# A change to a kernel

A Trainium2 kernel in raw Bass. Each change is traced through the code before it is run; then its result is given, and at the end why.

## The inputs

From the reference program:

~~~python
D_MODEL = 1024
BATCH = 1
SEQ = 256
DEPTH = 2
HEAD_DIM = 64
MOBA_HEADS = 8
MOBA_BLOCK = 256
MOBA_TOPK = 3
SB_HEADS = 8
MLA_HEADS = 8
MLA_Q_LORA = 256
MLA_KV_LORA = 128
MLA_NOPE = 64
MLA_ROPE = 32
MLA_V = 64
MLA_QK = MLA_NOPE + MLA_ROPE
ROPE_THETA = 500000.0
PARTIAL_ROT = HEAD_DIM // 4
Q_BLOCK = 128
D_FF = 2816
N_BRANCH = 3
BRANCH_W = 512
N_SUB = 3
EPS = 1e-6
MOBA_W = MOBA_HEADS * HEAD_DIM
SB_W = SB_HEADS * HEAD_DIM
SPLIT_1 = 3 * MOBA_W
SPLIT_2 = SPLIT_1 + 3 * SB_W
SPLIT_3 = SPLIT_2 + MLA_Q_LORA
SPLIT_4 = SPLIT_3 + MLA_KV_LORA
SPLIT_5 = SPLIT_4 + MLA_ROPE
N_IN = SPLIT_5 + N_BRANCH * D_MODEL
CHUNK = 64
N_MIXERS = 2
N_LAYERS_A = (DEPTH + 1) // 2
N_LAYERS_B = DEPTH // 2
A_HEADS = 8
A_HEAD_DIM = 64
A_V_DIM = 2 * A_HEAD_DIM
T5_BUCKETS = 32
T5_MAX_DIST = 1024
B_HEADS = 16
B_HEAD_DIM = D_MODEL // B_HEADS
LEFT_CHUNKS = 8
BAND = (LEFT_CHUNKS + 1) * CHUNK
MAX_REL = 256
N_EXPERTS = 16
N_GROUPS = 4
E_PER_GROUP = N_EXPERTS // N_GROUPS
TOPK_GROUPS = 1
def setup_inputs(seed=0):
    out = dict(first_inputs(seed))
    for name, value in second_inputs(seed + 1).items():
        if name != "x":
            out[name + "_2"] = value
    return out
def setup_inputs(seed=0):
    import zlib
    import numpy as np
    out = dict(_drawn_inputs(seed))
    spreads = {}
    factors = {'mla_q_norm': 3.23,
     'ada_b_2': 4.241,
     'norm_mix_g_2': 8.0,
     'norm_ffn_g_2': 3.979,
     't5_bias_2': 3.646,
     'a_q_gain_2': 8.0,
     'a_k_gain_2': 8.0,
     'a_lambda_2': 3.836,
     'a_subln_g_2': 8.0,
     'b_q_gain_2': 8.0,
     'b_k_gain_2': 8.0,
     'b_rel_bias_2': 8.0}
    for name, (base, spread) in spreads.items():
        noise = np.random.default_rng([zlib.crc32(name.encode()), seed]).standard_normal(out[name].shape)
        drawn = base * np.exp(spread * noise) if base else spread * noise
        out[name] = __import__('jax').numpy.asarray(drawn.astype(out[name].dtype))
    for name, factor in factors.items():
        out[name] = (out[name] * factor).astype(out[name].dtype)
    return out
~~~

## The kernel

This version passes the check below. Parts that the changes do not touch are left out, as marked.

~~~python
from contextlib import ExitStack
import math
import numpy as np
import concourse.bass as bass
from concourse import mybir
F32 = mybir.dt.float32
F32R = mybir.dt.float32r
ACT = mybir.ActivationFunctionType
ALU = mybir.AluOpType
AX = mybir.AxisListType.X
P = 128
S = 256
NT = S // P
D = 1024
KT = D // P
DEPTH = 2
FF = 2816
HD = 64
NH = 8
# ... lines 20 to 24 left out
EXP, EF = 16, 512
GROUPS = 4
# ... lines 27 to 30 left out
CW = 2048
SLOTS = 64
PAIRS = EXP // 2
STAGES = 6
# ... lines 35 to 37 left out
PARTS = 3
HEAD_CHUNKS = 16
NVEC = DEPTH * 9 + DEPTH * 6
SLICES = 3
UC = 2 * SLICES
UNITS = NVEC * KT // UC
# ... lines 44 to 46 left out
NSUB = DEPTH * 3 + DEPTH * 2
# ... lines 48 to 65 left out
    blocks, of = [("J", 1)], []
    for what in MIX_FILL:
# ... lines 68 to 76 left out
    at = {}
    def use(*what):
        at[what] = len(at)
# ... lines 80 to 84 left out
        for what in SLOT_TURNS.get(slot, []):
# ... lines 86 to 97 left out
        self.turns = {s: [] for s in range(slots)}
        for s, name, half in ((q_turns, "qT", 1), (k_turns, "kT", 1), (y_turns, "yT", 0)):
# ... lines 100 to 106 left out
        for what in [("yT", 1, 0), ("yT", 1, 1)]:
# ... lines 108 to 155 left out
    at = dict.fromkeys(kinds, 0)
    plan = []
    for step in steps:
# ... lines 159 to 190 left out
        for what in moe_extra(p):
# ... lines 192 to 210 left out
def staging_slots(plan):
    used, slots = [0] * RING, []
    first = [b["n"] for step, b in plan if step[0] == "ffn" and step[3]]
# ... lines 214 to 227 left out
def build(nc, wstream, ada_stream, c_in, xin, const_in, vec_in, bgate_in, lam_in, rbias_in, t5_in, rel_in, rw_in, out):
# ... lines 229 to 240 left out
    with ExitStack() as ctx:
        def sb(name, shape, dt=F32):
            return ctx.enter_context(nc.sbuf_tensor(name, shape, dt))
        def sem(name):
            return ctx.enter_context(nc.semaphore(name))
        stage = sb("stage", [P, STAGES, CW])
        w_at = nc.sbuf_base
        w_hi = sb("w_hi", [P, PARTS, CW], F32R)
        w_lo = sb("w_lo", [P, PARTS, CW], F32R)
# ... lines 250 to 253 left out
        hT_hi = sb("hT_hi", [P, KT, S], F32R)
        hT_lo = sb("hT_lo", [P, KT, S], F32R)
# ... lines 256 to 283 left out
        more = [z_mix[:].rearrange("p t c -> p (t c)")]
# ... lines 285 to 289 left out
        both = pair[:].rearrange("p a t c -> p a (t c)")
# ... lines 291 to 293 left out
        mod = sb("mod", [P, NVEC, KT])
# ... lines 295 to 317 left out
        gu = ctx.enter_context(nc.psum_tensor("gu", [P, 2, 512], F32))
# ... lines 319 to 323 left out
        chunk_ready = sem("chunk_ready")
        hi_ready = sem("hi_ready")
        pe_used = sem("pe_used")
# ... lines 327 to 369 left out
        ada_landed = [sem(f"ada_landed{q}") for q in range(SLICES)]
# ... lines 371 to 390 left out
        gate_out = sem("gate_out")
        gate_in = sem("gate_in")
        gate_rows = nc.dram_tensor("gate_rows", (NSUB, D), F32, kind="Internal").ap()
# ... lines 394 to 398 left out
        def moe_tile(n, n0):
# ... lines 400 to 405 left out
            return w_raw[:, e % 2, (n0 + e // 2) % PARTS, :]
# ... lines 407 to 424 left out
        def _(sp):
            def chunk(n, i=0, rounds=1):
                if not isinstance(i, int) or n >= STAGES:
                    past = any(0 <= n - n0 - 3 * MOE_BLOCKS < STAGES for n0 in moe_first)
                    sp.wait_ge(chunk_ready, n + 1 - (RING if past else STAGES) + STAGES * rounds * i)
                at = bass.ds(n + STAGES * rounds * i, 1)
                sp.dma_start(stage[:, n % STAGES, :], wstream[at].rearrange("a p c -> (a p) c")).then_inc(
                    landed[n % STAGES], 16)
            def ada_slice(unit, q, i=0):
                m = SLICES * unit + q
                if not isinstance(i, int) or m >= SLICES:
                    sp.wait_ge(slice_sum, m + 1 - SLICES + 2 * SLICES * i)
                at = bass.ds(m + 2 * SLICES * i, 1)
                sp.dma_start(ada_stage[:, q, :], ada_stream[at].rearrange("a p c -> (a p) c")).then_inc(
                    ada_landed[q], 16)
            def expert_chunk(n, n0):
                if n - n0 >= RING:
                    sp.wait_ge(chunk_ready, n + 1 - RING)
                elif n - n0 in EARLY:
                    sp.wait_ge(chunk_ready, n0 - HEAD_CHUNKS + STAGES)
                elif n - n0 >= STAGES:
                    sp.wait_ge(pe_used, n0 + PARTS)
                else:
                    sp.wait_ge(chunk_ready, n + 1 - STAGES)
                sp.dma_start(moe_tile(n, n0), wstream[n:n + 1].rearrange("a p c -> (a p) c")).then_inc(landed[slots[n][0]], 16)
            def gate_store(k):
                sp.wait_ge(gate_made, k + 1)
                sp.dma_start(gate_rows[k].rearrange("(c p) -> p c", p=P), mod[:, 3 * k + 2, :], allow_slow_non_contiguous=True).then_inc(gate_out, 16)
            def gate_spread(k):
                sp.wait_ge(gate_out, 16 * (k + 1))
                sp.dma_start(tok[:, 0, :], gate_rows[k].partition_broadcast(P)).then_inc(gate_in, 16)
            def stream(n, end):
                while n < end and any(0 <= n - n0 - 3 * MOE_BLOCKS < STAGES for n0 in moe_first):
                    chunk(n)
                    n += 1
                turns = (end - n) // STAGES
                if turns > 1:
                    with sp.Fori(0, turns) as i:
                        for s in range(STAGES):
                            chunk(n + s, i)
                    n += turns * STAGES
                for m in range(n, end):
                    chunk(m)
            n = 0
            for m in range((FIRST_UNITS + 1) * SLICES):
                while m == NORM_SLICES + SLICES and n < 8:
                    chunk(n)
                    n += 1
                ada_slice(m // SLICES, m % SLICES)
# ... lines 474 to 476 left out
            for k, n0 in dense_steps:
                stream(n, n0 + 8)
                if k:
                    sp.wait_ge(x_ready, NT * k)
                    for q in range(SLICES):
                        ada_slice(unit_base[k], q)
                stream(n0 + 8, n0 + 12)
                with sp.Fori(0, (FFN_UNITS - 1) // 2) as i:
                    for a in range(2):
                        for q in range(SLICES):
# ... lines 487 to 491 left out
                sp.wait_ge(tr_full, ffn_turns[k])
                gate_spread(k)
                if k in merged_turns:
                    n_out, turns = merged_turns[k]
# ... lines 496 to 498 left out
                    sp.wait_ge(tr_full, turns)
                    gate_spread(k + 1)
            for l, n0 in enumerate(moe_first):
# ... lines 502 to 509 left out
                sp.wait_ge(rs_req, head_means[k])
# ... lines 511 to 516 left out
                sp.wait_ge(tr_full, route_turns[k + 1])
# ... lines 518 to 522 left out
            sp.wait_ge(x_ready, NT * NSUB)
            sp.dma_start(out.rearrange("(t p) d -> p t d", p=P), x[:]).then_inc(st_out, 16)
            sp.wait_ge(st_out, 16)
        @block.gpsimd
        def _(pool):
# ... lines 528 to 530 left out
            def root(b, w, at=0, nth=0):
                nonlocal ups
                c = slice(at, at + w)
# ... lines 534 to 564 left out
        def _(act):
            ups = 0
            def hi(n, i=0, rounds=1):
                act.wait_ge(landed[slots[n][0]], 16 * (slots[n][1] + 1) + 16 * rounds * i)
                act.wait_ge(pe_used, n + 1 + STAGES * rounds * i)
                act.activation(w_hi[:, n % PARTS, :], stage[:, n % STAGES, :], ACT.Copy).then_inc(hi_ready, 1)
            def hi_half(n, h):
                if h == 0:
                    act.wait_ge(landed[slots[n][0]], 16 * (slots[n][1] + 1))
                    act.wait_ge(pe_used, n + 1)
# ... lines 575 to 616 left out
            def gated_square(b, k, t):
                if t:
                    act.wait_ge(pe_used, b["n"] + PARTS)
# ... lines 620 to 632 left out
            def ffn(b, nb, k):
                peeled, turns = block_order(nb)
# ... lines 635 to 644 left out
                def silu(g, i=0):
                    act.wait_ge(pe_used, n_b(g) + 1 + PARTS + STAGES * i)
                    if not isinstance(i, int) or g >= 1:
                        act.wait_ge(hid_ready, g0 + g + 2 * i)
                    act.activation(pair[:, 0], gu[:, :, 0:BLK], ACT.Silu).then_inc(sg_ready, 1)
                def n_b(g):
                    return n0 + 1 if g == 0 else n0 + 3 * g
                def turn_hi(g, u, i=0):
                    act.wait_ge(tr_full, u + 1 + 2 * i)
                    if not isinstance(i, int) or g >= 1:
                        act.wait_ge(pe_used, n0 + 3 * g + 1 + 1 + PARTS + STAGES * i)
# ... lines 656 to 671 left out
                act.wait_ge(pe_used, n0 + 1 + PARTS)
                act.activation(end_hi, tr[:, hidden_turn(b["u"], nb - 1) % 2, :], ACT.Copy).then_inc(th_ready, 1)
                ahead(n0 + 3 * nb)
            def moe(b, l):
                n0, u0 = b["n"], b["u"]
                end = n0 + 3 * MOE_BLOCKS
                def silu(p, j):
                    act.wait_ge(chunk_ready, moe_up_at(n0, p, j, 1, 1) + 1)
                    act.activation(both[:, j, 0:BLK], gu[:, j, 0:BLK], ACT.Silu).then_inc(sg_ready, 2)
# ... lines 681 to 704 left out
            def moe_dense(b):
                n0, g0, end = b["n"], b["hid"], b["n"] + 3 * MOE_BLOCKS
                l = moe_first.index(n0)
                def silu(g, i=0):
# ... lines 709 to 711 left out
                    act.activation(pair[:, 0], gu[:, :, 0:BLK], ACT.Silu).then_inc(sg_ready, 1)
# ... lines 713 to 724 left out
            def heads(b, hd):
# ... lines 726 to 729 left out
                def used(c):
                    act.wait_ge(pe_used, n0 + c + 1 + PARTS)
# ... lines 732 to 758 left out
                def y_high(half, r):
# ... lines 760 to 768 left out
                    act.activation(hT_hi[:, at:at + 2, :].rearrange("p a s -> p (a s)"), src, ACT.Copy).then_inc(th_ready, 1)
# ... lines 770 to 815 left out
            def two_maps(b):
                n0, m0, f0 = b["n"], b["hu"], b["fo"]
                def used(c):
                    act.wait_ge(pe_used, n0 + c + 1 + PARTS)
# ... lines 820 to 848 left out
                def copy(s_):
                    u = b["u"] + MAP_TR["turn", s_]
                    act.wait_ge(tr_full, u + 1)
                    act.wait_ge(tr_free, u + 2)
                    if s_ >= 2:
                        act.wait_ge(o_full, b["ov"] + s_ - 1)
                    act.activation(probT[:, s_ % 2, :], tr[:, u % 2, 0:384], ACT.Copy).then_inc(tr_free, 1)
# ... lines 856 to 931 left out
            def mixer(b, l):
# ... lines 933 to 936 left out
                def used(c):
                    act.wait_ge(pe_used, n0 + c + 1 + PARTS)
# ... lines 939 to 1058 left out
            for at, (step, b) in enumerate(plan):
# ... lines 1060 to 1117 left out
                elif kind == "route":
                    act.wait_ge(logits_made, step[1] + 1)
                    act.activation(logit_exp, gu[0:EXP, 1, 0:S], ACT.Exp, scale=-1.0).then_inc(th_ready, 1)
# ... lines 1121 to 1126 left out
        def _(dve):
# ... lines 1128 to 1141 left out
            def next_low(n, h):
                dve.wait_ge(hi_ready, n + 1) if h else dve.wait_ge(next_hi, 1)
                c = slice(h * D, (h + 1) * D)
                dve.tensor_tensor(w_lo[:, n % PARTS, c], stage[:, n % STAGES, c],
                                  w_hi[:, n % PARTS, c].bitcast(F32), ALU.subtract).then_inc(next_lo, 1)
# ... lines 1147 to 1191 left out
            def ada_bias(at, width, i=0):
                dve.wait_ge(slice_sum, (at + width) // 2 + 2 * SLICES * i)
# ... lines 1194 to 1222 left out
                own(dve.scalar_tensor_tensor(gate, gate, 1.0, vec[:, VEC["post"][0]:VEC["post"][0] + KT], ALU.add, ALU.mult))
# ... lines 1224 to 1232 left out
                    own(dve.scalar_tensor_tensor(gate, gate, 1.0, gain("post"), ALU.add, ALU.mult))
# ... lines 1234 to 1239 left out
            def ffn(b, k, nb):
                peeled, turns = block_order(nb)
                n0, g0, th0 = b["n"], b["hid"], b["th"]
                sg, hid = pair[:, 0], pair[:, 1]
                def silu(g, i=0):
                    dve.wait_ge(sg_ready, g0 + g + 1 + 2 * i)
                    dve.tensor_tensor(hid, sg, gu[:, :, BLK:2 * BLK], ALU.mult).then_inc(hid_ready, 1)
# ... lines 1247 to 1298 left out
            def moe(b, k, l):
                n0, th0 = b["n"], b["th"]
                u0 = b["u"]
                def take(what, dst):
                    u = u0 + MOE_TR[what]
                    dve.wait_ge(tr_full, u + 1)
                    dve.tensor_copy(dst, tr[:, u % 2, 0:dst.shape[-1]]).then_inc(tr_free, 1)
# ... lines 1306 to 1367 left out
            def rotate(x1, x2, cos, sin, w, o1=None, o2=None):
                shape = x1.shape[1:]
                def tmp(i):
                    v = rope_t[:, i, 0:w]
                    return v.rearrange("p (h f) -> p h f", h=shape[0]) if len(shape) == 2 else v
# ... lines 1373 to 1376 left out
                dve.tensor_tensor(x1 if o1 is None else o1, tmp(0), tmp(1), ALU.subtract)
                own(dve.tensor_tensor(x2 if o2 is None else o2, tmp(2), tmp(3), ALU.add))
            def heads(b, k, hd):
# ... lines 1380 to 1385 left out
                def by_head(i):
                    if i < 4:
                        at = 1024 * (i % 2) + 512 * (i // 2)
                        return proj[:, :, at:at + 512].rearrange("p t (h e) -> p t h e", e=HD), slice(16 * i, 16 * i + 16)
                    at = 512 * (i - 4)
                    return proj[:, :, at:at + 512].rearrange("p t (h e) -> p t h e", e=128), slice(8 * i - 32, 8 * i - 24)
                def mean(i):
                    v, c = by_head(i)
                    dve.wait_ge(sq_ready, b["sq"] + i + 1)
                    sq = tok[:, :, 512 * (i % 2):512 * (i % 2) + 512].rearrange("p t (h e) -> p t h e", e=v.shape[3])
                    dve.tensor_reduce(ss[:, c].rearrange("p (t h) -> p t h", t=NT), sq, AX, ALU.add).then_inc(rs_req, 1)
                def scale(i):
                    v, c = by_head(i)
                    dve.wait_ge(rs_done, b["req"] + i + 1)
                    f = rs[:, c].rearrange("p (t h) -> p t h", t=NT).unsqueeze(3).to_broadcast(list(v.shape))
                    dve.tensor_tensor(v, v, f, ALU.mult).then_inc(src_ready, 1)
                def take_turn(name, half, r):
                    src = turned(name, half, r)
                    at = 4 * half + 2 * r
                    if name == "yT":
                        i = 2 * half + r
                        if hd.which == "a":
                            row = tf[:, (b["tf"] + i) % 2, :]
                            dve.tensor_scalar(row, src, col("subln", 0), 0.8, ALU.mult, ALU.mult).then_inc(tf_ready, 1)
                            src = row
                        dve.wait_ge(th_ready, b["th"] + i + 1)
                        dve.tensor_tensor(flat(hT_lo[:, at:at + 2, :]), src, flat(hT_hi[:, at:at + 2, :]).bitcast(F32),
                                          ALU.subtract).then_inc(tr_free, 1)
                    elif name == "qT":
                        dve.tensor_scalar(flat(qk[:, at:at + 2, :]), src, col(hd.which + "_q", 0), HD ** -0.5,
                                          ALU.mult, ALU.mult).then_inc(tr_free, 1)
                    else:
                        dve.tensor_scalar(flat(qk[:, 8 + at:10 + at, :]), src, col(hd.which + "_k", 0), None,
                                          ALU.mult).then_inc(tr_free, 1)
# ... lines 1420 to 1453 left out
                def enter(s_):
                    if per == 2 and s_:
                        dve.wait_ge(a_ready, s_)
                    before = (0 if hd.which == "a" else 4) + s_ // 2 + 1
                    dve.wait_ge(bias_ld[s_ % 2], 16 * before)
# ... lines 1459 to 1467 left out
                take_turn("qT", 0, 0)
                take_turn("qT", 0, 1)
                scale(1)
                lo(n0 + 6)
                take_turn("kT", 0, 0)
                take_turn("kT", 0, 1)
                lo(n0 + 7)
                enter(0)
                if per == 2:
                    combine(0)
                for s_ in range(hd.slots):
                    early = hd.late != s_
                    if s_ >= 2:
                        emit(s_ - 2)
                    if early and s_ + 1 < hd.slots:
                        enter(s_ + 1)
                    for c, t in hd.fills.get(s_, []):
                        if t == 0:
                            lo(n0 + c + 2)
                    for i in hd.squares[s_]:
                        mean(i)
                    for what in hd.turns[s_]:
                        take_turn(*what)
                    if not early:
                        enter(s_ + 1)
                    turn_weights(s_)
                    if per == 2 and s_ + 1 < hd.slots:
                        combine(s_ + 1)
                    for i in hd.scales[s_]:
                        scale(i)
                emit(hd.slots - 2)
                emit(hd.slots - 1)
                lo(n0 + 15)
                if hd.which == "a":
                    mean(5)
                    scale(5)
                take_turn("yT", 1, 0)
                take_turn("yT", 1, 1)
            def two_maps(b):
# ... lines 1507 to 1512 left out
                def by_head(i):
# ... lines 1514 to 1518 left out
                    return proj[:, :, at:at + w].rearrange("p t (h e) -> p t h e", e=e), slice(c0, c0 + cols)
                def mean(i):
# ... lines 1521 to 1523 left out
                    sq = tok[:, :, to:to + w].rearrange("p t (h e) -> p t h e", e=v.shape[3])
                    dve.tensor_reduce(ss[:, c].rearrange("p (t h) -> p t h", t=NT), sq, AX, ALU.add).then_inc(rs_req, 1)
                def scale(i):
                    v, c = by_head(i)
                    dve.wait_ge(rs_done, b["req"] + i + 1)
                    f = rs[:, c].rearrange("p (t h) -> p t h", t=NT).unsqueeze(3).to_broadcast(list(v.shape))
# ... lines 1530 to 1542 left out
                def y_low(half, r):
                    at = 4 * half + 2 * r
                    dve.wait_ge(th_ready, b["th"] + 2 * half + r + 1)
                    dve.tensor_tensor(flat(hT_lo[:, at:at + 2, :]), tf[:, r, :], flat(hT_hi[:, at:at + 2, :]).bitcast(F32),
# ... lines 1547 to 1624 left out
            def mixer(b, l):
                n0, m0, f0 = b["n"], b["hu"], b["fo"]
                c0 = 6 * 512
                def copy_turn(what, dst):
                    u = b["u"] + MIX_TR[what]
                    dve.wait_ge(tr_full, u + 1)
                    dve.tensor_copy(dst, tr[0:dst.shape[0], u % 2, :]).then_inc(tr_free, 1)
# ... lines 1632 to 1726 left out
                def take_block(s_, t):
                    kind_, n, half = MIX_BLOCKS[FILL_BLOCK[s_]]
                    blk, c = FILL_BLOCK[s_], MIX_PRE + s_
                    dve.wait_ge(pe_used, n0 + c + 1 + PARTS) if t else dve.wait_ge(half_used, m0 + c - 3)
# ... lines 1731 to 1796 left out
            def residual(k, b, t, after=None):
# ... lines 1798 to 1801 left out
                for h in range(2):
# ... lines 1803 to 1809 left out
                    else:
                        dve.wait_ge(pe_used, b["n"] + PARTS)
# ... lines 1812 to 1827 left out
            for at, (step, b) in enumerate(plan):
                kind = step[0]
                if kind == "norm":
# ... lines 1831 to 1841 left out
                    def rest(r):
# ... lines 1843 to 1845 left out
                        dve.tensor_tensor(hT_lo[at], tf[:, (b["tf"] + r) % 2, :].rearrange("p (c s) -> p c s", c=4),
                                          hT_hi[at].bitcast(F32), ALU.subtract).then_inc(tr_free, 1)
# ... lines 1848 to 1912 left out
                elif kind == "route":
# ... lines 1914 to 1919 left out
                    def over(v, w):
                        return v.unsqueeze(2).to_broadcast([P, v.shape[1], w])
# ... lines 1922 to 1967 left out
        def _(pe):
            def mm3(dst, l_hi, l_lo, r_hi, r_lo, start, stop, signal=None):
                ins = pe.matmul(dst, l_hi, r_hi, start=start, stop=False, skip_group_check=True)
                if signal is not None:
                    ins.then_inc(signal, 1)
                pe.matmul(dst, l_hi, r_lo, start=False, stop=False, skip_group_check=True)
                return pe.matmul(dst, l_lo, r_hi, start=False, stop=stop, skip_group_check=True)
            def chunk_wait(n, i=0, rounds=1):
                pe.wait_ge(chunk_ready, n + 1 + STAGES * rounds * i)
# ... lines 1977 to 1984 left out
            def normed(b, part):
                def ready(t):
# ... lines 1987 to 1989 left out
                return ready
            def first_columns(b, dst, width=512):
                for t in range(NT):
                    for part in range(2):
                        r, n = 2 * t + part, b["n"] + part
                        s = n % PARTS
                        if t == 0:
                            chunk_wait(n)
                        pe.wait_ge(th_ready, b["th"] - 3 + r)
                        for k in range(4):
                            lhs = hT_hi[:, 4 * part + k, t * P:(t + 1) * P]
                            for w in (w_hi, w_lo):
                                pe.matmul(dst(t), lhs, w[:, s, k * 512:k * 512 + width], start=r % 2 == 0 and k == 0 and w is w_hi,
                                          stop=False, skip_group_check=True)
                        pe.wait_ge(tr_free, b["u"] - 1 + r)
                        for k in range(4):
                            ins = pe.matmul(dst(t), hT_lo[:, 4 * part + k, t * P:(t + 1) * P],
                                            w_hi[:, s, k * 512:k * 512 + width], start=False, stop=r % 2 == 1 and k == 3,
                                            skip_group_check=True)
                        if t:
                            ins.then_inc(pe_used, 1)
                        if t == 0:
                            norm_round(b["u"] - 4, b["tf"] - 4, 2 + part, b["src"] - 4)
            def columns(n, dst, k0, kts, first, last, width=512, src=(hT_hi, hT_lo), i=0, pitch=512, ready=None,
                        only=range(NT)):
                chunk_wait(n, i)
                s = n % PARTS
                for t in only:
                    if ready:
                        ready(t)
                    for k in range(kts):
                        c = slice(k * pitch, k * pitch + width)
                        lhs = [v[:, k0 + k, t * P:(t + 1) * P] for v in src]
                        ins = mm3(dst(t), lhs[0], lhs[1], w_hi[:, s, c], w_lo[:, s, c], first and k == 0, last and k == kts - 1)
                if t:
                    ins.then_inc(pe_used, 1)
            def last_rows(n, t, lhs):
                s = n % PARTS
                for h in range(2):
                    for k in range(2):
                        l_hi, l_lo = lhs(k, t)
                        c = slice(k * D + h * 512, k * D + (h + 1) * 512)
                        ins = mm3(acc[:, 2 * t + h, :], l_hi, l_lo, w_hi[:, s, c], w_lo[:, s, c], False, k == 1)
                    if t == 0:
                        ins.then_inc(half_done, 1)
                return ins
            def row_part(n, t, ks, lhs, last):
                s = n % PARTS
                for k in ks:
                    l_hi, l_lo = lhs(k, t)
                    for h in range(2):
                        c = slice(k * D + h * 512, k * D + (h + 1) * 512)
                        ins = mm3(acc[:, 2 * t + h, :], l_hi, l_lo, w_hi[:, s, c], w_lo[:, s, c], False, last and k == 1)
                return ins
            def rows(n, lhs, first, last, i=0, rounds=1):
                chunk_wait(n, i, rounds)
                s = n % PARTS
                for t in range(NT):
                    for k in range(2):
                        l_hi, l_lo = lhs(k, t)
                        for h in range(2):
                            c = slice(k * D + h * 512, k * D + (h + 1) * 512)
                            ins = mm3(acc[:, 2 * t + h, :], l_hi, l_lo, w_hi[:, s, c], w_lo[:, s, c],
                                      first and k == 0, last and k == 1)
                    if last and t == 0:
                        ins.then_inc(half_done, 1)
                ins.then_inc(pe_used, 1)
            def merged(r):
                return [tok[:, t, (2 * r + k) * P:(2 * r + k + 1) * P] for k in range(2) for t in range(NT)]
            def high_rows(n, lhs, turned):
                pe.wait_ge(th_ready, turned)
                chunk_wait(n)
                s = n % PARTS
                for t in range(NT):
                    for k in range(2):
                        for h in range(2):
                            c = slice(k * D + h * 512, k * D + (h + 1) * 512)
                            for w in (w_hi, w_lo):
                                pe.matmul(acc[:, 2 * t + h, :], lhs(k, t)[0], w[:, s, c], start=k == 0 and w is w_hi, stop=False,
                                          skip_group_check=True)
            def low_rows(n, lhs):
                s = n % PARTS
                for t in range(NT):
                    for k in range(2):
                        for h in range(2):
                            c = slice(k * D + h * 512, k * D + (h + 1) * 512)
                            ins = pe.matmul(acc[:, 2 * t + h, :], lhs(k, t)[1], w_hi[:, s, c], start=False, stop=False,
                                            skip_group_check=True)
                ins.then_inc(pe_used, 1)
            def turn(u, srcs, i=0, per=0, scaled=None):
                if scaled is None:
                    pe.wait_ge(tr_free, u + 1 + per * i)
                else:
                    pe.wait_ge(tf_ready, scaled)
                for j, src in enumerate(srcs):
                    rows_ = src.shape[-1]
                    ins = pe.transpose(tr[0:rows_, u % 2, j * P:(j + 1) * P], src, ident)
                ins.then_inc(tr_full, 1)
            def ffn(b, nb, k=None):
                peeled, turns = block_order(nb)
                n0, g0 = b["n"], b["hid"]
                def up(n, half, g, i=0, ready=None):
                    if half == 0:
                        pe.wait_ge(hid_ready, g0 + g + 2 * i)
                    columns(n, lambda t: gu[:, t, :], 4 * half, 4, half == 0, half == 1, i=i, ready=ready)
                def turn_hidden(g, i=0):
                    hid = pair[:, 1]
                    pe.wait_ge(hid_ready, g0 + g + 1 + 2 * i)
                    turn(hidden_turn(b["u"], g), [hid[:, t, c * P:(c + 1) * P] for c in range(2) for t in range(NT)], i, 2)
                def down(n, g, first=False, last=False, i=0):
                    pe.wait_ge(tr_free, hidden_turn(b["u"], g) + 1 + 2 + 2 * i)
                    rows(n, lambda k, t: tuple(v[:, (2 * k + t) * P:(2 * k + t + 1) * P] for v in (hid_hi, hid_lo)),
                         first, last, i)
                def block_(g, i=0):
                    up(n0 + 3 * g - 1, 0, g, i)
                    turn_hidden(g - 1, i)
                    up(n0 + 3 * g, 1, g, i)
                    down(n0 + 3 * g + 1, g - 1, isinstance(i, int) and g == 1, False, i)
                if k:
                    pe.wait_ge(hid_ready, g0)
                    first_columns(b, lambda t: gu[:, t, :])
                else:
                    for half in range(2):
                        up(n0 + half, half, 0, ready=normed(b, half))
                for g in range(1, 1 + peeled):
                    block_(g)
                with pe.Fori(0, turns - 1) as i:
# ... lines 2117 to 2127 left out
                chunk_wait(prev)
# ... lines 2129 to 2132 left out
                chunk_wait(last)
                last_rows(last, 0, of(end_hi, end_lo))
                row_part(prev, 1, (0, 1), of(hid_hi, hid_lo), False).then_inc(pe_used, 1)
                row_part(last, 1, (0, 1), of(end_hi, end_lo), True).then_inc(pe_used, 1)
            def moe(b, l):
# ... lines 2138 to 2145 left out
                def gather(q, r):
# ... lines 2147 to 2149 left out
                    for a in range(2):
                        c = slice((2 * r + a) * P, (2 * r + a + 1) * P)
# ... lines 2152 to 2155 left out
                def extra(p):
                    for what in moe_extra(p):
# ... lines 2158 to 2165 left out
                        else:
                            dst = bank(what)
                            for j in range(4):
                                rows_, e_ = slice(SLOTS * (j % 2), SLOTS * (j % 2) + SLOTS), 4 * what[1] + j
                                for t in range(NT):
                                    ins = small_mm(dst[rows_, j // 2:j // 2 + 1], pick[:, what[1] % 2, t, j].bitcast(F32),
# ... lines 2172 to 2175 left out
                def up(p, j, half):
# ... lines 2177 to 2184 left out
                    for k in range(4):
                        if k % 2 == 0:
                            landed_at(n + k // 2)
                        for e in range(2):
                            rows_, at = slice(SLOTS * e, SLOTS * e + SLOTS), SLOTS * (2 * (p % 2) + e)
                            ins = small_mm(gu[rows_, j, :], got[q % 2][:, 4 * half + k, at:at + SLOTS],
# ... lines 2191 to 2201 left out
                def down(p, h):
# ... lines 2203 to 2206 left out
                    for k in range(4):
# ... lines 2208 to 2211 left out
                        for e in range(2):
                            rows_, at = slice(SLOTS * e, SLOTS * e + SLOTS), P * k + SLOTS * e
# ... lines 2214 to 2231 left out
                pe.nop().then_inc(pe_used, 3 * MOE_BLOCKS)
# ... lines 2233 to 2250 left out
            def moe_dense(b):
# ... lines 2252 to 2295 left out
                pe.nop().then_inc(pe_used, 3 * MOE_BLOCKS)
# ... lines 2297 to 2300 left out
            def small_mm(dst, lhs, rhs, start=True, stop=True):
                return pe.matmul(dst, lhs, rhs, start=start, stop=stop, skip_group_check=True)
            def heads(b, hd):
# ... lines 2304 to 2309 left out
                def half(c, t, dst, k0, first, last):
                    n = n0 + c
                    if t == 0:
                        chunk_wait(n)
                    for k in range(4):
                        cols = slice(k * 512, (k + 1) * 512)
                        lhs = [v[:, k0 + k, t * P:(t + 1) * P] for v in (hT_hi, hT_lo)]
                        ins = mm3(dst, *lhs, w_hi[:, n % PARTS, cols], w_lo[:, n % PARTS, cols], first and k == 0, last and k == 3)
                    return ins
                def take_turn(name, half, r):
                    at = 512 * half + 2 * r * P + (1024 if name == "kT" else 0)
                    if name == "yT":
                        if hd.which == "a":
                            pe.wait_ge(src_ready, b["src"] + 5 + half)
                        else:
                            pe.wait_ge(o_free, b["ov"] + 8 * (half + 1))
                    else:
                        pe.wait_ge(src_ready, b["src"] + 1 + 2 * half + (name == "kT"))
                    turn(u_of(name, half, r), [proj[:, t, at + j * P:at + (j + 1) * P] for j in range(2) for t in range(NT)])
                def fill(c, t):
# ... lines 2330 to 2340 left out
                    ins.then_inc(pe_used if t else half_used, 1)
                def scores(j):
# ... lines 2343 to 2346 left out
                    for qt, (o, w) in enumerate(((0, 128), (128, 256))):
                        for a in range(2):
                            p = slice(HD * a, HD * a + HD)
                            ins = small_mm(gu[:, a, o:o + w], qk[p, j, qt * P:(qt + 1) * P], qk[p, 8 + j, 0:w])
# ... lines 2351 to 2377 left out
                for part in range(2):
                    columns(n0 + 2 + part, lambda t: acc[:, 2 + t, :], 4 * part, 4, part == 0, part == 1)
                pe.wait_ge(pre_out, b["po"] + 1)
                columns(n0 + 4, lambda t: acc[:, t, :], 0, 4, True, False)
                take_turn("qT", 0, 0)
                take_turn("qT", 0, 1)
                columns(n0 + 5, lambda t: acc[:, t, :], 4, 4, False, True)
                take_turn("kT", 0, 0)
                take_turn("kT", 0, 1)
                pe.wait_ge(pre_out, b["po"] + 3)
                scores_for(0)
                for s_ in range(hd.slots):
                    early = hd.late != s_
                    halves = hd.fills.get(s_, [])
                    cut = (len(halves) + 1) // 2
                    if early:
                        scores_for(s_ + 1)
                    for c, t in halves[:cut]:
                        fill(c, t)
                    for what in hd.turns[s_]:
                        take_turn(*what)
                    if not early:
                        scores_for(s_ + 1)
                    turn_weights(s_)
                    for c, t in halves[cut:]:
                        fill(c, t)
                    if s_:
                        out(s_ - 1)
                last = hd.slots - 1
                out(last)
                pe.wait_ge(o_free, b["ov"] + last)
                half(13, 0, acc[:, 0, :], 0, True, False).then_inc(half_used, 1)
                take_turn("yT", 1, 0)
                take_turn("yT", 1, 1)
                half(13, 1, acc[:, 2, :], 0, True, False).then_inc(pe_used, 1)
                copied("yT", 1, 1)
                half(14, 0, acc[:, 1, :], 4, False, True).then_inc(half_used, 1)
                half(14, 1, acc[:, 3, :], 4, False, True).then_inc(pe_used, 1)
                half(15, 0, acc[:, 0, :], 4, False, True).then_inc(half_done, 1)
                half(15, 1, acc[:, 2, :], 4, False, True).then_inc(pe_used, 1)
            def two_maps(b):
# ... lines 2419 to 2423 left out
                def part(c, t, dst, k0, ks, first, last):
                    n = n0 + c
                    chunk_wait(n)
                    for k in ks:
                        cols = slice(k * 512, (k + 1) * 512)
                        lhs = [v[:, k0 + k, t * P:(t + 1) * P] for v in (hT_hi, hT_lo)]
                        ins = mm3(dst, *lhs, w_hi[:, n % PARTS, cols], w_lo[:, n % PARTS, cols], first and k == 0, last and k == 3)
                    return ins
                def fill(c, t):
# ... lines 2433 to 2442 left out
                    ins.then_inc(pe_used if t else half_used, 1)
                def take_turn(name, half, r):
                    at = 512 * half + 2 * r * P + (1024 if name == "kT" else 0)
                    if name == "yT":
                        pe.wait_ge(src_ready, b["src"] + (5 if half == 0 else 6 + r))
                    else:
                        pe.wait_ge(src_ready, b["src"] + 1 + 2 * half + (name == "kT"))
                    turn(u_of(name, half, r), [proj[:, t, at + j * P:at + (j + 1) * P] for j in range(2) for t in range(NT)])
                def scores(s_):
# ... lines 2452 to 2455 left out
                    for qt, (o, w) in enumerate(((0, 128), (128, 256))):
                        for a in range(2):
                            p = slice(HD * a, HD * a + HD)
                            ins = small_mm(gu[:, a, o:o + w], qk[p, s_, qt * P:(qt + 1) * P], qk[p, 8 + s_, 0:w])
# ... lines 2460 to 2476 left out
                for c in range(2):
                    columns(n0 + 2 + c, lambda t: acc[:, 2 + t, :], 4 * c, 4, c == 0, c == 1)
                pe.wait_ge(pre_out, b["po"] + 1)
                columns(n0 + 4, lambda t: acc[:, t, :], 0, 4, True, False)
                take_turn("qT", 0, 0)
                take_turn("qT", 0, 1)
                columns(n0 + 5, lambda t: acc[:, t, :], 4, 4, False, True, only=(0,))
                take_turn("kT", 0, 0)
                take_turn("kT", 0, 1)
                columns(n0 + 5, lambda t: acc[:, t, :], 4, 4, False, True, only=(1,))
# ... lines 2487 to 2506 left out
                take_turn("qT", 1, 0)
                take_turn("qT", 1, 1)
# ... lines 2509 to 2535 left out
                part(13, 1, acc[:, 2, :], 0, range(4), True, False).then_inc(pe_used, 1)
# ... lines 2537 to 2542 left out
                part(14, 1, acc[:, 3, :], 4, range(2, 4), False, True).then_inc(pe_used, 1)
                part(15, 0, acc[:, 0, :], 4, range(4), False, True).then_inc(half_done, 1)
                part(15, 1, acc[:, 2, :], 4, range(4), False, True).then_inc(pe_used, 1)
            def mixer(b, l):
# ... lines 2547 to 2552 left out
                def half(c, t, dst, k0, first, last, src=(hT_hi, hT_lo)):
                    n = n0 + c
                    if t == 0:
                        chunk_wait(n)
                    for k in range(4):
                        cols = slice(k * 512, (k + 1) * 512)
                        ins = mm3(dst, *(v[:, k0 + k, t * P:(t + 1) * P] for v in src), w_hi[:, n % PARTS, cols],
                                  w_lo[:, n % PARTS, cols], first and k == 0, last and k == 3)
                    ins.then_inc(pe_used if t else half_used, 1)
                def up_q(t, pair_):
# ... lines 2563 to 2568 left out
                    ins.then_inc(pe_used if t else half_used, 1)
                def up_kv(t, pair_):
# ... lines 2571 to 2575 left out
                    ins.then_inc(pe_used if t else half_used, 1)
# ... lines 2577 to 2587 left out
                chunk_wait(n0 + 4)
                up_q(0, acc[:, 0:2, :])
                up_q(1, gu)
                chunk_wait(n0 + 5)
# ... lines 2592 to 2647 left out
                def suffix(s_):
                    a, sp = s_ - 2 * NH, soft_p[:, s_ % 2, :]
# ... lines 2650 to 2657 left out
                    small_mm(c[:, 128:256], ones, sp[:, 256:384], False, True).then_inc(c_full, 1)
# ... lines 2659 to 2711 left out
            pe.nop().then_inc(pe_used, PARTS)
            pe.wait_ge(ld, 16 * N_LD)
            for step, b in plan:
# ... lines 2715 to 2738 left out
                elif kind == "out":
# ... lines 2740 to 2748 left out
                    for t in range(NT):
                        for c in range(2, 4):
                            if t == 0:
                                pe.wait_ge(tr_free, b["u"] + c - 1)
                                chunk_wait(b["n"] + c)
# ... lines 2754 to 2757 left out
                            if t:
                                ins.then_inc(pe_used, 1)
                elif kind == "route":
# ... lines 2761 to 2784 left out
                    bank, sent, before = acc[:, 0, :], rt[:, 3, :], cst("before")
                    s0, s1 = sent[:, 0:EXP], sent[:, EXP:2 * EXP]
                    for dst, terms in ((0, ((before, s0),)), (EXP, ((before, s1), (ones, s0))),
# ... lines 2788 to 2791 left out
def constants():
    c = np.zeros((P, N_CONST), np.float32)
    def put(name, v):
        c[:, CONST[name][0]:CONST[name][1]] = np.asarray(v, np.float32).reshape(P, -1)
    r = np.arange(P)
    put("ident", np.eye(P))
    put("ones", np.ones((P, P)))
    put("tri", (r[:, None] >= r[None, :]))
    put("before", (r[:, None] < r[None, :]))
    put("slots", np.tile(r, (P, 1)))
    keep = r[None, :] <= r[:, None]
    put("causal", np.where(np.concatenate([keep, np.ones((P, P), bool), keep], 1), 0.0, -BIG))
    keep = r[:, None] < r[None, :]
    put("strict", np.where(np.concatenate([keep, np.ones((P, P), bool), keep], 1), 0.0, -BIG))
    for name, rot in (("p", ROT), ("m", ROPE)):
        inv = np.power(np.float32(THETA), -np.arange(0, rot, 2, dtype=np.float32) / np.float32(rot)).astype(np.float32)
        ang = np.arange(S, dtype=np.float32)[:, None] * inv[None, :]
        for f, fn in (("cos", np.cos), ("sin", np.sin)):
            put(f"{f}_{name}", fn(ang).astype(np.float32).reshape(NT, P, rot // 2).transpose(1, 0, 2))
    put("rank", np.tile(np.arange(EXP, 0, -1), (P, NT)))
    put("grank", np.tile(np.arange(GROUPS, 0, -1), (P, NT)))
    return c
def bias_windows(a):
    q = np.concatenate([np.broadcast_to(np.arange(P)[:, None], (P, P)), np.broadcast_to(np.arange(P, S)[:, None], (P, S))], 1)
    k = np.concatenate([np.arange(P), np.arange(S)])[None, :]
    rel, shut = k - q, k // BAND_CHUNK > q // BAND_CHUNK
    n = np.abs(rel)
    large = 8 + (np.log(np.maximum(n, 1).astype(np.float32) / np.float32(8)) / math.log(1024 / 8) * 8).astype(np.int32)
    bucket = np.where(rel > 0, 16, 0) + np.where(n < 8, n, np.minimum(large, 15))
    t5, rel_bias = a["t5_bias_2"][bucket].transpose(2, 0, 1).copy(), a["b_rel_bias_2"][0][:, rel + S]
    t5[:, shut] = rel_bias[:, shut] = -BIG
    return t5, rel_bias
def weight_stream(a):
    n_chunks = make_plan()[-1][1]["n"]
    w = np.zeros((n_chunks, P, CW), np.float32)
    at = 0
    def tiles(m, kt, width):
        return m.reshape(kt, P, width).transpose(1, 0, 2)
    def add(block, pitch=None):
        nonlocal at
        kt, width = block.shape[1], block.shape[2]
        pitch = pitch or width
        w[at].reshape(P, CW)[:, :kt * pitch].reshape(P, kt, pitch)[:, :, :width] = block
        at += 1
    def ffn(blocks):
        held = None
        for g, u, d in blocks:
            for half in range(2):
                r = slice(512 * half, 512 * half + 512)
                add(np.concatenate([tiles(g[r], 4, BLK), tiles(u[r], 4, BLK)], 2))
            if held is not None:
                add(held)
            held = tiles(d, 2, D)
# ... lines 2845 to 2849 left out
        for half in range(2):
            add(tiles(m[512 * half:512 * half + 512], 4, width), 512)
    for l in range(DEPTH):
        dense_ffn(l, 0)
        w_in = a["mix_w_in"][l]
        def columns(c, part, width=512):
            add(tiles(w_in[512 * part:512 * part + 512, c:c + width], 4, width), 512)
        for part in range(2):
            columns(3072, part, PROJ_W - 3072)
        for part in range(2):
            columns(0, part)
        add(tiles(a["mla_w_uq"][l], 2, 768))
        add(tiles(a["mla_w_ukv"][l], 1, 1024))
        for part in range(2):
            columns(512, part)
        for what in MIX_FILL:
            if what[0] == "J":
                columns(512 * what[1], what[2])
            elif what[0] == "G":
                _, n, half, part = what
                columns(PROJ_W + n * D + half * 512, part)
# ... lines 2871 to 2873 left out
        for c in range(4):
            add(tiles(a["mix_w_out"][l][256 * c:256 * c + 256], 2, D))
        dense_ffn(l, 1)
    for l, which in enumerate("ab"):
        for j in (0, 2, 4, 1, 3, 5):
            col_blocks(a[f"{which}_w_qkv_2"][0][:, 512 * j:512 * j + 512])
        for r, c in ((0, 1), (0, 0), (1, 1), (1, 0)):
            add(tiles(a[f"{which}_w_o_2"][0][512 * r:512 * r + 512, 512 * c:512 * c + 512], 4, 512))
        for p in range(PAIRS):
            for j in range(2):
                for half in range(2):
                    r, c = slice(512 * half, 512 * half + 512), slice(BLK * j, BLK * j + BLK)
                    pair_ = [np.concatenate([tiles(a["moe_w_gate_2"][l, e][r, c], 4, BLK),
                                             tiles(a["moe_w_up_2"][l, e][r, c], 4, BLK)], 2) for e in (2 * p, 2 * p + 1)]
                    for k in (0, 2):
                        add(np.concatenate([block[:, k:k + 2] for block in pair_], 1))
            for half in range(2):
                pair_ = [tiles(a["moe_w_down_2"][l, e][:, 512 * half:512 * half + 512], 4, 512) for e in (2 * p, 2 * p + 1)]
                for k in (0, 2):
                    add(np.concatenate([block[:, k:k + 2] for block in pair_], 1))
    assert at == n_chunks, (at, n_chunks)
    return w
def modulation_stream(a):
    w = np.concatenate([a[name][l] for name in ("ada_w", "ada_w_2") for l in range(DEPTH)], 1)
    w = w.T.reshape(UNITS * SLICES, 2, P, D).transpose(0, 2, 1, 3)
    return w.reshape(UNITS * SLICES, P, 2 * D)
def column_vectors(a):
    v = np.zeros((P, N_VEC), np.float32)
    def put(name, *parts):
        cols = np.concatenate([np.asarray(p).reshape(-1, P).T for p in parts], 1)
        v[:, VEC[name][0]:VEC[name][1]] = cols
    put("ada_b", a["ada_b"], a["ada_b_2"])
    second = [p for l in range(DEPTH) for p in (a["norm_mix_g_2"][l], a["norm_ffn_g_2"][l])]
    put("pre", a["norm_pre"], *second)
    put("post", a["norm_post"])
    put("q_norm", a["mla_q_norm"])
    put("kv_norm", a["mla_kv_norm"])
    for name, src in (("a_q", "a_q_gain_2"), ("a_k", "a_k_gain_2"), ("b_q", "b_q_gain_2"), ("b_k", "b_k_gain_2")):
        put(name, np.tile(a[src][0], 2))
    put("subln", a["a_subln_g_2"])
    return v
def kernel(**inputs):
    import concourse.bacc as _bacc
    from concourse.bass_utils import run_bass_kernel_spmd as _run
    a = {k: np.asarray(v) for k, v in inputs.items()}
    t5_win, rel_win = bias_windows(a)
    rw = a["router_w_2"].reshape(KT, P, EXP).transpose(1, 0, 2).reshape(P, KT * EXP)
    arrays = {
        "wstream": weight_stream(a), "ada_stream": modulation_stream(a),
        "c_in": np.stack([np.asarray(a["c"]).reshape(D), np.asarray(a["c_2"]).reshape(D)]), "x_in": a["x"][0], "const_in": constants(), "vec_in": column_vectors(a),
        "bgate_in": a["mix_b_gate"].reshape(DEPTH, 3 * D), "lam_in": a["a_lambda_2"].reshape(4 * HD),
        "rbias_in": a["router_bias_2"], "t5_in": t5_win, "rel_in": rel_win,
        "rw_in": rw,
    }
    arrays = {k: np.ascontiguousarray(v) for k, v in arrays.items()}
    nc = _bacc.Bacc("TRN2", target_bir_lowering=False, num_devices=1, dynamic_dma_scratch_size=1024)
    aps = [nc.dram_tensor(k, v.shape, mybir.dt.from_np(v.dtype), kind="ExternalInput").ap() for k, v in arrays.items()]
    out = nc.dram_tensor("x_out", (S, D), F32, kind="ExternalOutput").ap()
    build(nc, *aps, out)
    r = _run(nc, [arrays], core_ids=[0])
    return r.results[0]["x_out"].reshape(1, S, D)
~~~

## The check

Each version is built for the chip and then run in the instruction-level simulator with its race detector on. The run must end, and the outputs must be finite and agree with the reference within bounds. A version can fail by a data race, a semaphore race, a deadlock, NaN or inf, wrong values, a read of memory that it has not written, or a refusal by the build. The simulator fills memory that was never written with NaN and refuses most reads of bytes that still belong to an earlier tile. The race detector takes semaphore waits and drains, with what follows from them, as order. Queue order serves between TensorE's matmuls and transposes, except in the row-tile case below; on another engine it does not order a compute instruction's write after an earlier compute instruction's read, whatever the distance. It also counts as data races, when nothing orders them, two engines on one PSUM bank and 32-partition quadrant, reads included; two matmuls from different row tiles of one tiling mode into one bank and quadrant; and two Pool instructions in which different Q7 cores both read or both write the same 16 partitions, the cores being counted from each operand's start partition. A wait on an engine's compute instruction covers its earlier compute instructions. Most reads of SBUF or PSUM bytes last written under another tensor's name are refused, padding included.

## Change 1, to the kernel above

~~~diff
--- before.py
+++ after.py
@@ -2023,6 +2023,24 @@
                         ins = mm3(dst(t), lhs[0], lhs[1], w_hi[:, s, c], w_lo[:, s, c], first and k == 0, last and k == kts - 1)
                 if t:
                     ins.then_inc(pe_used, 1)
+            def columns_by_row_halves(n, k0, first, i=0):
+                chunk_wait(n, i)
+                s = n % PARTS
+                upper, lower = slice(64, 128), slice(0, 64)
+                def half(step, rows_):
+                    k, (l, r), t = step
+                    return pe.matmul(gu[:, t, :], l[rows_, k0 + k, t * P:(t + 1) * P], r[rows_, s, k * 512:(k + 1) * 512],
+                                     start=first and rows_ is upper and k == 0 and (l, r) == (hT_hi, w_hi), stop=False,
+                                     skip_group_check=True)
+                before = None
+                for k in range(4):
+                    for sides in ((hT_hi, w_hi), (hT_hi, w_lo), (hT_lo, w_hi)):
+                        for t in range(NT):
+                            half((k, sides, t), upper)
+                            if before:
+                                half(before, lower)
+                            before = k, sides, t
+                half(before, lower).then_inc(pe_used, 1)
             def last_rows(n, t, lhs):
                 s = n % PARTS
                 for h in range(2):
@@ -2091,7 +2109,10 @@
                 def up(n, half, g, i=0, ready=None):
                     if half == 0:
                         pe.wait_ge(hid_ready, g0 + g + 2 * i)
-                    columns(n, lambda t: gu[:, t, :], 4 * half, 4, half == 0, half == 1, i=i, ready=ready)
+                    if ready:
+                        columns(n, lambda t: gu[:, t, :], 4 * half, 4, half == 0, half == 1, i=i, ready=ready)
+                    else:
+                        columns_by_row_halves(n, 4 * half, half == 0, i)
                 def turn_hidden(g, i=0):
                     hid = pair[:, 1]
                     pe.wait_ge(hid_ready, g0 + g + 1 + 2 * i)
~~~

### Trace

1. The diff in order.
 - Hunk 1 adds `columns_by_row_halves(n, k0, first, i)` on TensorE. It waits on `chunk_ready` through `chunk_wait`. It reads `hT_hi`, `hT_lo`, `w_hi` and `w_lo` on partitions 64 to 127 or 0 to 63, writes both banks of `gu`, and increments `pe_used` once, on its last matmul.
 - Hunk 2 changes `up` inside the PE `ffn`. A call with `ready` still uses `columns`; any other call uses the new helper with `k0 = 4 * half` and `first = half == 0`.

2. Who reaches the helper? `block_` calls `up(n0 + 3 * g - 1, 0, g, i)` and `up(n0 + 3 * g, 1, g, i)`, both without `ready`. The printed loop `for g in range(1, 1 + peeled): block_(g)` is one caller. The `Fori` body is left out, and so is `block_order`, so the peeled count is not shown. Block 0 either passes `normed(b, half)` or goes through `first_columns`. The FFN has 2816 columns, so the blocks after block 0 must still compute their gate and up columns, and the printed route for that is `up`.

3. Semaphore counts. The old helper made one `pe_used` increment per chunk, under `if t:` after the loop, where t is 1. The new one makes one on `half(before, lower)`. The `chunk_wait(n, i)` has the same argument; `rounds` defaults to 1 in both. For g = 1, half 0 uses chunk n0 + 2 and half 1 uses n0 + 3, as before. No count moves, so no wait is starved. The last matmul's increment stands after every earlier matmul of the helper, and the check lets a wait on an engine's compute instruction cover its earlier compute instructions.

4. Operands. `l[rows_, k0 + k, t * P:(t + 1) * P]` is 64 partitions by 128 columns and `r[rows_, s, k * 512:(k + 1) * 512]` is 64 by 512. Both start at partition 0 or both at 64, which are legal row positions. The output `gu[:, t, :]` is 128 partitions by 512 fp32, exactly one 2 KiB bank. `gu` is `[P, 2, 512]`, so t = 0 and t = 1 lie in different banks. Each pair of operands is F32R on both sides, as in `mm3`. Nothing here is refused on the printed lines.

5. Arithmetic. The products are hi·hi, hi·lo and lo·hi for four values of k, each split into two halves of the contraction. The list holds 4 x 3 x 2 = 24 steps, so 48 matmuls, against 24 full ones before. Each step gets one upper and one lower half: the lower one is issued one step late, and the last after the loop. The sum is complete.

6. Flags. Is `start` set once per bank? It needs `rows_ is upper`, k = 0 and the pair `(hT_hi, w_hi)`, which holds for one step at t = 0 and one at t = 1, when `first` is true. Those are issued before the matching lower halves. `start` clears the written bits of its own bank over the quadrants written, so the two groups do not disturb each other. In half 1 `first` is false and the sums continue. `stop` is now never true; the Trainium skill's PSUM page says that last_mm has no observable effect, and `skip_group_check=True` is passed. This place closes, provided the matmuls land in order.

7. Issue order, by hand, writing U for partitions 64 to 127 and L for 0 to 63, with the bank in brackets.
 - Step 0 (k 0, hi/hi, t 0): U0[0]; `before` is None.
 - Step 1 (k 0, hi/hi, t 1): U1[1], L0[0].
 - Step 2 (k 0, hi/lo, t 0): U2[0], L1[1].
 - Step 3 (t 1): U3[1], L2[0].
 - Middle, step 12 (k 2, hi/hi, t 0): U12[0], L11[1].
 - Last, step 23 (k 3, lo/hi, t 1): U23[1], L22[0], then L23[1] after the loop.

8. Does alternating t keep two row tiles off one bank? The U-then-L pair inside a step goes to different banks: U1[1] then L0[0]. Across the step boundary the picture differs: L0[0] is followed at once by U2[0], both into bank 0 and all four quadrants, from rows 0 to 63 and rows 64 to 127. The same happens with L1[1] then U3[1], L11[1] then U13[1], and L22[0] is preceded by U22[0] with only U23[1] between. At the end U23[1], L22[0], L23[1] again puts both row tiles on bank 1.

9. Is there an order between them? Inside the loops no `wait_ge` is issued; the only wait is `chunk_wait` at the top. No drain stands between the halves. For TensorE, queue order serves except across row tiles. The Trainium skill's PSUM page states that different row tiles cannot access one bank at the same time, that software has to synchronise them, and that two such writes into one bank and quadrant raise PSUM_COLLISION. The TensorE page's in-order completion of matmuls does not close this: row-tiled matmuls start a few ns apart and stream together, so accesses still overlap. The pair is open.

10. Are the halves of one tiling mode? Both span 64 rows by 128 output columns, so yes. For comparison, `scores` uses `p = slice(HD * a, HD * a + HD)` with output `gu[:, a, o:o + w]`: row tile 0 writes only bank 0 and row tile 64 only bank 1. That arrangement keeps one row tile per bank; the new helper gives each bank both.

11. Other accesses on `gu`. The readers, `silu` on ACT and the multiply on DVE, wait `pe_used` for `n_b(g) + 1 + PARTS` or wait on `sg_ready`, which follows the second chunk's final increment. The write of half 0 still sits behind `hid_ready`. These orders are unchanged.

12. Weighing. Counts, shapes, flags and sums hold. The single fault is the pair L0[0] and U2[0], with U0[0] and L0[0] beside it: two row tiles of one mode writing one PSUM bank and quadrants with nothing ordering them, on every call of the helper. It does not depend on scheduling chance. The forecast is a data race, a PSUM bank conflict between matmuls.

Verdict before the run: it fails with a data race (chance of passing: 4 in 100).

### Result

The version failed with a data race.

~~~text
PsumBankConflict: PSUM bank conflict (core 0): PE WRITE(gu) and the earlier PE WRITE(gu) both use PSUM bank 4, partitions 0-31, and nothing orders them: the earlier instruction is PE instruction #65 and engine PE is only synchronized with PE instructions through #64. PSUM collision: two Tensor Engine matmuls from different row tiles (stationary operands at SBUF partitions 64 and 0, tiling mode 64x128) write the same PSUM bank quadrant (partitions 0-127 and 0-127) without ordering. The PE array runs different row tiles of one tiling mode concurrently; on trn2 this is NRT error 1004 (PSUM_COLLISION) at 4 or more fp32 columns per matmul and silently wrong sums at 1-2 columns.
Prior Instruction I-7699 :  PE Matmult wait:S[chunk_ready]>=3 out=[dt.float32@gu_set:[[1024, 128], [1, 512]]] in=[dt.float32r@w_hi_set+397312:[[6144, 64], [1, 512]], dt.float32r@hT_hi_set+131072:[[2048, 64], [1, 128]]] start_tensor_calc=True stop_tensor_calc=False tile_size=(64, 128) tile_position=(64, 0) 
Current Instruction I-7701 :  PE Matmult out=[dt.float32@gu_set:[[1024, 128], [1, 512]]] in=[dt.float32r@w_hi_set+4096:[[6144, 64], [1, 512]], dt.float32r@hT_hi_set:[[2048, 64], [1, 128]]] start_tensor_calc=False stop_tensor_calc=False tile_size=(64, 128) tile_position=(0, 0) 
~~~

## Trying a fix

Step 12 names it: instructions #65, `start_tensor_calc=True` at row 64, and I-7701 at row 0 are U0[0] and L0[0], both on `gu`, PSUM bank 4. Each tile must keep one bank, with PE waits before banks swap and between chunks.

~~~diff
--- before.py
+++ after.py
@@ -391,4 +391,5 @@
         gate_out = sem("gate_out")
         gate_in = sem("gate_in")
+        row_swap = sem("row_swap")
         gate_rows = nc.dram_tensor("gate_rows", (NSUB, D), F32, kind="Internal").ap()
         N_LD = 5
@@ -2024,22 +2025,22 @@
                 if t:
                     ins.then_inc(pe_used, 1)
-            def columns_by_row_halves(n, k0, first, i=0):
+            swaps = 0
+            def columns_by_row_halves(n, k0, first, swapped, i=0):
                 chunk_wait(n, i)
+                pe.wait_ge(pe_used, n + PARTS + STAGES * i)
                 s = n % PARTS
                 upper, lower = slice(64, 128), slice(0, 64)
-                def half(step, rows_):
-                    k, (l, r), t = step
-                    return pe.matmul(gu[:, t, :], l[rows_, k0 + k, t * P:(t + 1) * P], r[rows_, s, k * 512:(k + 1) * 512],
-                                     start=first and rows_ is upper and k == 0 and (l, r) == (hT_hi, w_hi), stop=False,
-                                     skip_group_check=True)
-                before = None
-                for k in range(4):
-                    for sides in ((hT_hi, w_hi), (hT_hi, w_lo), (hT_lo, w_hi)):
-                        for t in range(NT):
-                            half((k, sides, t), upper)
-                            if before:
-                                half(before, lower)
-                            before = k, sides, t
-                half(before, lower).then_inc(pe_used, 1)
+                for flip in range(2):
+                    for k in range(4):
+                        for l, r in ((hT_hi, w_hi), (hT_hi, w_lo), (hT_lo, w_hi)):
+                            for rows_, t in ((upper, flip), (lower, 1 - flip)):
+                                ins = pe.matmul(gu[:, t, :], l[rows_, k0 + k, t * P:(t + 1) * P],
+                                                r[rows_, s, k * 512:(k + 1) * 512],
+                                                start=first and flip == 0 and k == 0 and l is hT_hi and r is w_hi,
+                                                stop=False, skip_group_check=True)
+                    if flip == 0:
+                        ins.then_inc(row_swap, 1)
+                        pe.wait_ge(row_swap, swapped + 4 * i)
+                ins.then_inc(pe_used, 1)
             def last_rows(n, t, lhs):
                 s = n % PARTS
@@ -2105,4 +2106,7 @@
                 ins.then_inc(tr_full, 1)
             def ffn(b, nb, k=None):
+                nonlocal swaps
+                swap0 = swaps
+                swaps += 2 * (nb - 1)
                 peeled, turns = block_order(nb)
                 n0, g0 = b["n"], b["hid"]
@@ -2113,5 +2117,5 @@
                         columns(n, lambda t: gu[:, t, :], 4 * half, 4, half == 0, half == 1, i=i, ready=ready)
                     else:
-                        columns_by_row_halves(n, 4 * half, half == 0, i)
+                        columns_by_row_halves(n, 4 * half, half == 0, swap0 + 2 * (g - 1) + half + 1, i)
                 def turn_hidden(g, i=0):
                     hid = pair[:, 1]
~~~

Each phase gives row 64 one bank and row 0 the other; the `row_swap` wait orders the exchange, and the `pe_used` wait orders half 1 behind half 0. Each bank starts once and receives 24 products per chunk. The risk is the new count: it takes two calls per block after block 0 and two blocks per `Fori` turn, which likely holds in the left-out body. A mismatch would deadlock or miss an order. Chance of passing: 84 in 100.

The patched version passed the check.

The run confirms that the patched row-tile code has no unordered bank sharing and that the values and counts hold; the patched version was not run on a chip. The patch cures the fault. The `pe_used` wait is needed before half 1. Before half 0 `hid_ready` already orders the writes to `gu`; from g = 2 on the wait there also orders half 0 behind the previous block's `down`, which writes `acc`, and this fault does not need that order. The forecast's `Fori` count rested on left-out lines; `hid_ready`'s `2 * i` supports it.

## Why change 1 failed

The rule that decides the case is in the message and in the Trainium skill's PSUM page: different row tiles cannot access one bank at the same time, and software must order them. TensorE queue order is not enough. A chip is harmed too: both give error 1004 at four or more fp32 columns per matmul, and these write 512.

Before the change `columns` used operands over all 128 partitions, so these matmuls had one row tile.

The trace in hindsight. Steps 8 and 9 decided it.

Step 8 is false in "L22[0] is preceded by U22[0] with only U23[1] between": the order is U22[0], L21[1], U23[1], L22[0], so two matmuls stand between.

Step 12 ranks "the pair L0[0] and U2[0]" first, with U0[0] and L0[0] beside it; the reported pair is the latter, which comes earlier in issue order. Step 8 found this kind of fault, but it is step 12 that names the reported pair.

The failing run settles that one intervening matmul on the other bank gives no order. Step 2 noted that the `Fori` body and `block_order` are left out; the reported call, with n = 2, fits the g = 1 block if n0 is 0. That the patched version ends and passes fits two helper calls for each block after block 0.

To carry over. When matmuls use different row tiles of one tiling mode, as in a contraction split at partitions 0 and 64, check that two of them never write the same PSUM bank and quadrant without a semaphore wait or a drain that orders them; alternating output banks between matmuls does not supply that order.
